# Entry stage of the fused two-block kernel: the token sums of squares are divided between ScalarE and VectorE, and the first weight split and the first residual copies are reordered

A Trainium2 kernel in raw Bass, reviewed for correctness before it was run.

## The reference

~~~python
import jax, jax.numpy as jnp
from jax import lax
import numpy as np
import math
D_MODEL = 1024
BATCH = 1
SEQ = 512
DEPTH = 2
N_HEADS = 16
HEAD_DIM = D_MODEL // N_HEADS
D_FF = -(-8 * D_MODEL // (3 * 256)) * 256
N_A_LAYERS = DEPTH // 2
N_B_LAYERS = DEPTH - N_A_LAYERS
BLOCK = 128
ROPE_THETA = 10000.0
NORM_EPS = 1e-6
DILATED_BRANCHES = ((128, 1), (512, 4), (2048, 16))
def _rmsnorm(h, g):
    hf = h.astype(jnp.float32)
    y = hf * lax.rsqrt(jnp.mean(hf * hf, axis=-1, keepdims=True) + NORM_EPS)
    return (y * g.astype(jnp.float32)).astype(h.dtype)
def _rope(a):
    s, d = a.shape[1], a.shape[3]
    inv_freq = ROPE_THETA ** (-jnp.arange(0, d, 2, dtype=jnp.float32) / d)
    ang = jnp.arange(s, dtype=jnp.float32)[:, None] * inv_freq[None, :]
    cos = jnp.cos(ang)[:, None, :]
    sin = jnp.sin(ang)[:, None, :]
    af = a.astype(jnp.float32)
    a1, a2 = af[..., : d // 2], af[..., d // 2:]
    return jnp.concatenate([a1 * cos - a2 * sin, a2 * cos + a1 * sin], axis=-1).astype(a.dtype)
def _swiglu(h, w_gate, w_up, w_down):
    return (jax.nn.silu(h @ w_gate) * (h @ w_up)) @ w_down
def _stick_breaking(q, k, v):
    b, s, h, d = q.shape
    nq = s // BLOCK
    scale = d ** -0.5
    kh = k.transpose(0, 2, 1, 3)
    vh = v.transpose(0, 2, 1, 3)
    qblk = q.reshape(b, nq, BLOCK, h, d).transpose(1, 0, 3, 2, 4)
    key_pos = jnp.arange(s)
    def one_block(args):
        qb, bi = args
        qpos = bi * BLOCK + jnp.arange(BLOCK)
        strict = key_pos[None, :] < qpos[:, None]
        z = jnp.einsum('bhqd,bhkd->bhqk', qb, kh).astype(jnp.float32) * scale
        log_stay = jnp.where(strict, jax.nn.log_sigmoid(-z), 0.0)
        log_after = lax.cumsum(log_stay, axis=3, reverse=True) - log_stay
        w = jnp.where(strict, jnp.exp(jax.nn.log_sigmoid(z) + log_after), 0.0)
        return jnp.einsum('bhqk,bhkd->bhqd', w, vh.astype(jnp.float32)).astype(q.dtype)
    out = lax.map(one_block, (qblk, jnp.arange(nq)))
    return out.transpose(1, 0, 3, 2, 4).reshape(b, s, h, d)
def _to_blocks(a, r):
    b, s, h, d = a.shape
    n = s // r
    nb = -(-n // BLOCK)
    a = a.reshape(b, n, r, h, d).transpose(0, 2, 3, 1, 4)
    a = jnp.pad(a, ((0, 0), (0, 0), (0, 0), (0, nb * BLOCK - n), (0, 0)))
    return a.reshape(b, r, h, nb, BLOCK, d)
def _from_blocks(a, s):
    b, r, h, nb, blk, e = a.shape
    n = s // r
    a = a.reshape(b, r, h, nb * blk, e)[:, :, :, :n]
    return a.transpose(0, 3, 1, 2, 4).reshape(b, s, h, e)
def _dilated_branch(qb, kb, vb, steps):
    nb = qb.shape[3]
    scale = qb.shape[-1] ** -0.5
    k_prev = jnp.concatenate([jnp.zeros_like(kb[:, :, :, :1]), kb[:, :, :, :-1]], axis=3)
    v_prev = jnp.concatenate([jnp.zeros_like(vb[:, :, :, :1]), vb[:, :, :, :-1]], axis=3)
    k_band = jnp.concatenate([k_prev, kb], axis=4)
    v_band = jnp.concatenate([v_prev, vb], axis=4)
    z = jnp.einsum('brhnqd,brhnkd->brhnqk', qb, k_band).astype(jnp.float32) * scale
    qi = jnp.arange(BLOCK)[:, None]
    kj = jnp.arange(2 * BLOCK)[None, :]
    dist = BLOCK + qi - kj
    key_idx = (jnp.arange(nb)[:, None, None] - 1) * BLOCK + kj[None]
    valid = (dist >= 0)[None] & (dist <= steps)[None] & (key_idx >= 0)
    z = jnp.where(valid, z, -jnp.inf)
    m = jnp.max(z, axis=-1, keepdims=True)
    p = jnp.exp(z - m)
    den = jnp.sum(p, axis=-1, keepdims=True)
    o = jnp.einsum('brhnqk,brhnkd->brhnqd', p, v_band.astype(jnp.float32)) / den
    lse = m + jnp.log(den)
    return o, lse
def _dilated_attention(q, kv_blocks):
    s = q.shape[1]
    outs, lses = [], []
    for (window, r), (kb, vb) in zip(DILATED_BRANCHES, kv_blocks):
        o, lse = _dilated_branch(_to_blocks(q, r), kb, vb, window // r)
        outs.append(_from_blocks(o, s))
        lses.append(_from_blocks(lse, s))
    wts = jax.nn.softmax(jnp.stack(lses, axis=0), axis=0)
    return jnp.sum(wts * jnp.stack(outs, axis=0), axis=0).astype(q.dtype)
def first_inputs(seed: int = 0) -> dict:
    key = jax.random.key(seed)
    ks = jax.random.split(key, 14)
    d, f = D_MODEL, D_FF
    nrm = lambda k, shape, fan: jax.random.normal(k, shape, jnp.float32) * fan ** -0.5
    gain = lambda k, shape: 1.0 + 0.02 * jax.random.normal(k, shape, jnp.float32)
    return {
        "x": jax.random.normal(ks[0], (BATCH, SEQ, d), jnp.float32),
        "norm_mix": gain(ks[1], (DEPTH, d)),
        "w_qkv_a": nrm(ks[2], (N_A_LAYERS, d, 3 * d), d),
        "w_o_a": nrm(ks[3], (N_A_LAYERS, d, d), d),
        "norm_kv": gain(ks[4], (d,)),
        "w_kv": nrm(ks[5], (d, 2 * d), d),
        "w_q_b": nrm(ks[6], (N_B_LAYERS, d, d), d),
        "w_o_b": nrm(ks[7], (N_B_LAYERS, d, d), d),
        "norm_ffn": gain(ks[8], (DEPTH, d)),
        "w_gate": nrm(ks[9], (DEPTH, d, f), d),
        "w_up": nrm(ks[10], (DEPTH, d, f), d),
        "w_down": nrm(ks[11], (DEPTH, f, d), f),
        "norm_final": gain(ks[12], (d,)),
    }
def first_block(x, norm_mix, w_qkv_a, w_o_a, norm_kv, w_kv, w_q_b, w_o_b,
              norm_ffn, w_gate, w_up, w_down, norm_final):
    b, s, d = x.shape
    h = x
    kv_blocks = None
    for layer in range(DEPTH):
        hn = _rmsnorm(h, norm_mix[layer])
        if layer < N_A_LAYERS:
            q, k, v = jnp.split(hn @ w_qkv_a[layer], 3, axis=-1)
            q = q.reshape(b, s, N_HEADS, HEAD_DIM)
            k = k.reshape(b, s, N_HEADS, HEAD_DIM)
            v = v.reshape(b, s, N_HEADS, HEAD_DIM)
            o = _stick_breaking(q, k, v).reshape(b, s, d)
            h = h + o @ w_o_a[layer]
        else:
            j = layer - N_A_LAYERS
            if layer == N_A_LAYERS:
                kv = _rmsnorm(h, norm_kv) @ w_kv
                ks_, vs_ = jnp.split(kv, 2, axis=-1)
                ks_ = _rope(ks_.reshape(b, s, N_HEADS, HEAD_DIM))
                vs_ = vs_.reshape(b, s, N_HEADS, HEAD_DIM)
                kv_blocks = tuple((_to_blocks(ks_, r), _to_blocks(vs_, r))
                                  for (_, r) in DILATED_BRANCHES)
            q = _rope((hn @ w_q_b[j]).reshape(b, s, N_HEADS, HEAD_DIM))
            o = _dilated_attention(q, kv_blocks).reshape(b, s, d)
            h = h + o @ w_o_b[j]
        h = h + _swiglu(_rmsnorm(h, norm_ffn[layer]), w_gate[layer], w_up[layer], w_down[layer])
    return _rmsnorm(h, norm_final)
DEPTH_2 = 1
HG_HEADS = 4
HG_KDIM = 128
HG_VDIM = 128
HG_KWIDTH = HG_HEADS * HG_KDIM
HG_WIDTH = HG_HEADS * HG_VDIM
DA_HEADS = 4
DA_HEAD_DIM = 64
DA_WIDTH = DA_HEADS * 2 * DA_HEAD_DIM
MIX_WIDTH = HG_WIDTH + DA_WIDTH
IN_SIZES = (HG_KWIDTH, HG_KWIDTH, HG_WIDTH, HG_WIDTH, DA_WIDTH, DA_WIDTH, DA_WIDTH)
IN_WIDTH = sum(IN_SIZES)
D_FF_2 = -(-8 * D_MODEL // (3 * 256)) * 256
CHUNK = 64
Q_BLOCK = 128
EPS = 1e-6
N_MOD = 6
def rmsnorm(x, w):
    x32 = x.astype(jnp.float32)
    y = x32 * lax.rsqrt(jnp.mean(x32 * x32, axis=-1, keepdims=True) + EPS)
    return (y * w.astype(jnp.float32)).astype(x.dtype)
def alibi_slopes(n):
    return jnp.asarray(np.array([2.0 ** (-8.0 * (h + 1) / n) for h in range(n)], dtype=np.float32))
def hgrn2(q, f_logit, i, g, lb, gnorm_w):
    B, T, _ = q.shape
    n = T // CHUNK
    f = lb + (1.0 - lb) * jax.nn.sigmoid(f_logit.astype(jnp.float32))
    logf = jnp.log(f)
    k = 1.0 - f
    def heads(t, d):
        return t.reshape(B, n, CHUNK, HG_HEADS, d).transpose(1, 0, 3, 2, 4)
    qc = heads(q.astype(jnp.float32), HG_KDIM)
    kc = heads(k, HG_KDIM)
    vc = heads(i.astype(jnp.float32), HG_VDIM)
    bc = jnp.cumsum(heads(logf, HG_KDIM), axis=3)
    causal = jnp.tril(jnp.ones((CHUNK, CHUNK), dtype=bool))[:, :, None]
    def step(S, inp):
        qb, kb, vb, bb = inp
        o_inter = jnp.einsum('bhtk,bhkv->bhtv', qb * jnp.exp(bb), S)
        rel = bb[:, :, :, None, :] - bb[:, :, None, :, :]
        decay = jnp.exp(jnp.where(causal, rel, -jnp.inf))
        A = jnp.einsum('bhtk,bhsk,bhtsk->bhts', qb, kb, decay)
        o = o_inter + jnp.einsum('bhts,bhsv->bhtv', A, vb)
        blast = bb[:, :, -1:, :]
        S_new = jnp.exp(blast[:, :, 0, :])[..., None] * S + jnp.einsum('bhsk,bhsv->bhkv', kb * jnp.exp(blast - bb), vb)
        return S_new, o
    S0 = jnp.zeros((B, HG_HEADS, HG_KDIM, HG_VDIM), jnp.float32)
    _, o = lax.scan(step, S0, (qc, kc, vc, bc))
    o = o.transpose(1, 0, 3, 2, 4).reshape(B, T, HG_HEADS, HG_VDIM)
    o = rmsnorm(o, gnorm_w) * jax.nn.silu(g.reshape(B, T, HG_HEADS, HG_VDIM).astype(jnp.float32))
    return o.reshape(B, T, HG_WIDTH).astype(q.dtype)
def diff_attention(q, k, v, lam, lambda_init, subln_w):
    B, T, _ = q.shape
    d = DA_HEAD_DIM
    q = q.reshape(B, T, DA_HEADS, 2, d).transpose(0, 2, 3, 1, 4)
    k = k.reshape(B, T, DA_HEADS, 2, d).transpose(0, 2, 3, 1, 4)
    v = v.reshape(B, T, DA_HEADS, 2 * d).transpose(0, 2, 1, 3)
    scale = d ** -0.5
    slopes = alibi_slopes(DA_HEADS)
    pos = jnp.arange(T)
    outs = []
    for blk in range(T // Q_BLOCK):
        lo, hi = blk * Q_BLOCK, (blk + 1) * Q_BLOCK
        qb, kb, vb = q[:, :, :, lo:hi], k[:, :, :, :hi], v[:, :, :hi]
        s = jnp.einsum('bhmqd,bhmkd->bhmqk', qb, kb).astype(jnp.float32) * scale
        dist = (pos[lo:hi, None] - pos[None, :hi]).astype(jnp.float32)
        s = s - (slopes[:, None, None] * dist)[None, :, None]
        s = jnp.where(dist >= 0, s, -jnp.inf)
        p = jax.nn.softmax(s, axis=-1)
        w = p[:, :, 0] - lam * p[:, :, 1]
        outs.append(jnp.einsum('bhqk,bhkv->bhqv', w.astype(v.dtype), vb))
    o = jnp.concatenate(outs, axis=2)
    o = rmsnorm(o, subln_w) * (1.0 - lambda_init)
    return o.transpose(0, 2, 1, 3).reshape(B, T, DA_WIDTH)
def second_inputs(seed: int = 0) -> dict:
    key = jax.random.key(seed)
    ks = jax.random.split(key, 20)
    f32 = jnp.float32
    nrm = lambda k, shape, s: jax.random.normal(k, shape, f32) * s
    return {
        "x": nrm(ks[0], (BATCH, SEQ, D_MODEL), 1.0),
        "c": nrm(ks[1], (BATCH, D_MODEL), 1.0),
        "w_ada": nrm(ks[2], (DEPTH_2, D_MODEL, N_MOD * D_MODEL), 0.5 * D_MODEL ** -0.5),
        "b_ada": nrm(ks[3], (DEPTH_2, N_MOD * D_MODEL), 0.01),
        "norm1_w": 1.0 + nrm(ks[4], (DEPTH_2, D_MODEL), 0.02),
        "w_in": nrm(ks[5], (DEPTH_2, D_MODEL, IN_WIDTH), D_MODEL ** -0.5),
        "hgrn_lb_logits": nrm(ks[6], (DEPTH_2 + 1, HG_KWIDTH), 0.5),
        "hgrn_gnorm_w": 1.0 + nrm(ks[7], (DEPTH_2, HG_VDIM), 0.02),
        "diff_lambda_q1": nrm(ks[8], (DEPTH_2, DA_HEAD_DIM), 0.1),
        "diff_lambda_k1": nrm(ks[9], (DEPTH_2, DA_HEAD_DIM), 0.1),
        "diff_lambda_q2": nrm(ks[10], (DEPTH_2, DA_HEAD_DIM), 0.1),
        "diff_lambda_k2": nrm(ks[11], (DEPTH_2, DA_HEAD_DIM), 0.1),
        "diff_subln_w": 1.0 + nrm(ks[12], (DEPTH_2, 2 * DA_HEAD_DIM), 0.02),
        "w_out": nrm(ks[13], (DEPTH_2, MIX_WIDTH, D_MODEL), MIX_WIDTH ** -0.5),
        "norm2_w": 1.0 + nrm(ks[14], (DEPTH_2, D_MODEL), 0.02),
        "w_ffn_gate": nrm(ks[15], (DEPTH_2, D_MODEL, D_FF_2), D_MODEL ** -0.5),
        "w_ffn_up": nrm(ks[16], (DEPTH_2, D_MODEL, D_FF_2), D_MODEL ** -0.5),
        "w_ffn_down": nrm(ks[17], (DEPTH_2, D_FF_2, D_MODEL), D_FF_2 ** -0.5),
        "final_norm_w": 1.0 + nrm(ks[18], (D_MODEL,), 0.02),
    }
def second_block(x, c, w_ada, b_ada, norm1_w, w_in, hgrn_lb_logits, hgrn_gnorm_w,
              diff_lambda_q1, diff_lambda_k1, diff_lambda_q2, diff_lambda_k2, diff_subln_w,
              w_out, norm2_w, w_ffn_gate, w_ffn_up, w_ffn_down, final_norm_w):
    offs = np.cumsum(IN_SIZES)[:-1].tolist()
    lower_bounds = jnp.cumsum(jax.nn.softmax(hgrn_lb_logits.astype(jnp.float32), axis=0), axis=0)
    h = x
    for l in range(DEPTH_2):
        mod = jax.nn.silu(c) @ w_ada[l] + b_ada[l]
        sh1, sc1, g1, sh2, sc2, g2 = jnp.split(mod[:, None, :], N_MOD, axis=-1)
        u = rmsnorm(h, norm1_w[l]) * (1.0 + sc1) + sh1
        proj = u @ w_in[l]
        hq, hf, hi, hg, aq, ak, av = jnp.split(proj, offs, axis=-1)
        o_hg = hgrn2(hq, hf, hi, hg, lower_bounds[l], hgrn_gnorm_w[l])
        lambda_init = 0.8 - 0.6 * math.exp(-0.3 * l)
        lam = (jnp.exp(jnp.sum(diff_lambda_q1[l].astype(jnp.float32) * diff_lambda_k1[l].astype(jnp.float32)))
               - jnp.exp(jnp.sum(diff_lambda_q2[l].astype(jnp.float32) * diff_lambda_k2[l].astype(jnp.float32)))
               + lambda_init)
        o_da = diff_attention(aq, ak, av, lam, lambda_init, diff_subln_w[l])
        mix = jnp.concatenate([o_hg, o_da.astype(o_hg.dtype)], axis=-1) @ w_out[l]
        h = h + g1 * mix
        u = rmsnorm(h, norm2_w[l]) * (1.0 + sc2) + sh2
        ff = (jax.nn.silu(u @ w_ffn_gate[l]) * (u @ w_ffn_up[l])) @ w_ffn_down[l]
        h = h + g2 * ff
    return rmsnorm(h, final_norm_w)
def setup_inputs(seed=0):
    out = dict(first_inputs(seed))
    for name, value in second_inputs(seed + 1).items():
        if name != "x":
            out[name + "_2"] = value
    return out
def reference(
    x, norm_mix, w_qkv_a, w_o_a, norm_kv, w_kv, w_q_b, w_o_b, norm_ffn, w_gate, w_up, w_down,
    norm_final, c_2, w_ada_2, b_ada_2, norm1_w_2, w_in_2, hgrn_lb_logits_2, hgrn_gnorm_w_2,
    diff_lambda_q1_2, diff_lambda_k1_2, diff_lambda_q2_2, diff_lambda_k2_2, diff_subln_w_2,
    w_out_2, norm2_w_2, w_ffn_gate_2, w_ffn_up_2, w_ffn_down_2, final_norm_w_2,
):
    x = first_block(
        x, norm_mix, w_qkv_a, w_o_a, norm_kv, w_kv, w_q_b, w_o_b, norm_ffn, w_gate, w_up,
        w_down, norm_final,
    )
    return second_block(
        x, c_2, w_ada_2, b_ada_2, norm1_w_2, w_in_2, hgrn_lb_logits_2, hgrn_gnorm_w_2,
        diff_lambda_q1_2, diff_lambda_k1_2, diff_lambda_q2_2, diff_lambda_k2_2, diff_subln_w_2,
        w_out_2, norm2_w_2, w_ffn_gate_2, w_ffn_up_2, w_ffn_down_2, final_norm_w_2,
    )
_drawn_inputs = setup_inputs
def setup_inputs(seed=0):
    import zlib
    import numpy as np
    out = dict(_drawn_inputs(seed))
    spreads = {}
    factors = {'norm_mix': 3.272,
     'norm_kv': 8.0,
     'norm_ffn': 2.922,
     'norm_final': 2.708,
     'b_ada_2': 4.443,
     'norm1_w_2': 7.539,
     'hgrn_gnorm_w_2': 8.0,
     'diff_lambda_k1_2': 4.634,
     'diff_lambda_q2_2': 64.0,
     'diff_lambda_k2_2': 64.0,
     'diff_subln_w_2': 64.0,
     'norm2_w_2': 8.0,
     'final_norm_w_2': 7.678}
    for name, (base, spread) in spreads.items():
        noise = np.random.default_rng([zlib.crc32(name.encode()), seed]).standard_normal(out[name].shape)
        drawn = base * np.exp(spread * noise) if base else spread * noise
        out[name] = __import__('jax').numpy.asarray(drawn.astype(out[name].dtype))
    for name, factor in factors.items():
        out[name] = (out[name] * factor).astype(out[name].dtype)
    return out
~~~

## The kernel before

This version passed the check below.

Parts that the change does not touch are left out, as marked.

~~~python
from contextlib import ExitStack
import concourse.bass as bass
import numpy as np
from concourse import mybir
P = 128
S = 512
D = 1024
KT = D // P
NB = S // P
F = 2816
FT = F // P
PAIRS = 8
HG = 4
EPS = 1e-6
UNIT = KT * P
KIB = 1024
F32 = mybir.dt.float32
F32R = mybir.dt.float32r
BF16 = mybir.dt.bfloat16
U8 = mybir.dt.uint8
ALU = mybir.AluOpType
ACT = mybir.ActivationFunctionType
AX_X = mybir.AxisListType.X
EXP_LN = "natural_log_exp_and_others"
SILU = "silu_and_others"
LEVELS = (64, 32, 16, 8, 4, 2, 1)
EARLY = (6, 7, 2, 3)
EARLY_MIX = (6, 7, 5, 3)
THIRD = (2, 3)
FIRST_PART, REST_PART = (0, 1, 2, 4, 5, 6), (7,)
OFF = (0, 512, 1024, 896)
TRI = 1280
VEC = {}
# ... lines 34 to 40 left out
NVEC = _at
DUO = [(kind, 0) for kind in "fqigvd"]
# ... lines 43 to 45 left out
UNIT_OF = {name: n for n, name in enumerate(DUO)}
BANK_OF = {"f": 7, "q": 6, "i": 7, "g": 6, "v": 7, "d": 6, "k": 6}
SOURCE = {"q": ("recur", 0), "f": ("recur", 1), "i": ("recur", 2), "g": ("recur", 3),
# ... lines 49 to 78 left out
def build(nc, a, out):
    ctx = ExitStack()
    with ctx:
# ... lines 82 to 90 left out
        def sem(name):
            return ctx.enter_context(nc.semaphore(name))
# ... lines 93 to 119 left out
        region = top[0]
        token_sum, token_var, token_log, token_root, token_rstd = (small[:, 34 + 4 * n:38 + 4 * n] for n in range(5))
        spread = [wada[:, :], tmps[:, 0:2].rearrange("p a b -> p (a b)"), tmps[:, 2:4].rearrange("p a b -> p (a b)")]
        diagonal = tmp[4]
        rows = place("rows", [P, NB, D], F32, base + 16 * KIB)
# ... lines 125 to 195 left out
        restart, elog_d, cum, hv, droot, onew = sqsum, tmp[0], tmp[1], tmp[2], tmp[3], tmp[4]
        xin = layout(region)("xin", [P, NB, D], F32)
        ps = ctx.enter_context(nc.psum_tensor("ps", [P, 8, S], F32))
        tri_ps = [ps[:, 3 * i:3 * i + 3, :].rearrange("p b n -> p (b n)")[:, 0:TRI] for i in range(2)]
# ... lines 200 to 204 left out
        before, used = 0, [0] * 4
        for name, count, body, ring in (("qkv", 8, 3, 3), ("o_a", 2, 4, 4), ("gu0", 11, 4, 4), ("down0", 4, 6, 3),
                                        ("qkvb", 8, 3, 3), ("o_b", 2, 4, 4), ("gu1", 11, 4, 4), ("down1", 4, 6, 3),
                                        ("duo", 1, len(DUO), 4), ("mix", 2, 4, 4),
# ... lines 209 to 218 left out
        U = {u.name: u for u in phases}
# ... lines 220 to 224 left out
        def load_units(sp, at1):
            for u in phases:
# ... lines 227 to 253 left out
                if u.first == 0 or u.name == "o_b":
                    for j in range(u.body):
                        if u.first == 0 and j == 1:
                            for b in (1, 3):
                                sp.wait_ge(x_in[b], 16)
                        if u.name == "o_b" and j == 1:
                            swap_halves(sp, at1, PAIRS - 2, 1)
# ... lines 261 to 270 left out
        def ahead(u, t, j, end):
            if end and u.last and j + 2 >= u.body:
                return None
            return (t, j + 2) if j + 2 < u.body else (t + 1, j + 2 - u.body)
        def split_hi(act, u, pos, freed=2):
            if pos is None:
                return
# ... lines 278 to 280 left out
            wait(act, mm_done, u.number(t, j) - freed)
            act.activation(whi[:, s, 0:n], raw[:, s, 0:n], ACT.Copy).then_inc(hi_done, 1)
        def split_lo(eng, u, pos, in_turn=False):
            if pos is None:
                return
            t, j = pos
            s, n = u.slot(j), u.widths[j] * P
            eng.wait_ge(hi_done, u.number(t, j) + 1)
            if in_turn:
                eng.wait_ge(lo_done, u.number(t, j))
            eng.tensor_tensor(wlo[:, s, 0:n], raw[:, s, 0:n], whi[:, s, 0:n].bitcast(F32),
                              ALU.subtract).then_inc(lo_done, 1)
        def product(pe, u, t, j, bank, hi, lo, k0=0, start=True, stop=True, ready=None, midway=None, part=None,
                    late=None, read=None):
            pe.wait_ge(lo_done, u.number(t, j) + 1)
            s, n = u.slot(j), u.widths[j]
            for k in range(n) if part is None else part:
                w = slice(k * P, (k + 1) * P)
                if k == 5 and midway is not None:
                    midway()
                if k == n - 1 and late is not None:
                    late()
                if callable(ready):
                    ready(k0 + k)
                elif ready is not None:
                    wait(pe, ready, k0 + k + 1)
                pe.matmul(ps[:, bank], whi[:, s, w], hi[:, k0 + k], start=start and k == 0, stop=False)
                pe.matmul(ps[:, bank], whi[:, s, w], lo[:, k0 + k], start=False, stop=False)
                mm = pe.matmul(ps[:, bank], wlo[:, s, w], hi[:, k0 + k], start=False,
                               stop=stop and k == n - 1)
                if read is not None and k < n - 1:
                    mm.then_inc(read, 1)
            if k == n - 1:
                mm.then_inc(mm_done, 1)
        def hold(eng, signal, value):
            wait(eng, signal, value)
            if not isinstance(value, int):
                eng.sem_inc(held[eng], 1)
        def column(name, k, n=1):
            at = VEC[name][0]
            return vec[:, bass.ds(k + at, n)] if not isinstance(k, int) else vec[:, at + k:at + k + n]
        const_in = sem("const_in")
        stick_in = sem("stick_in")
        short = sem("short")
        x_in = [sem(f"x_in{b}") for b in range(NB)]
        vec_in = sem("vec_in")
        e_squared, e_root, e_rstd, e_total = sem("e_squared"), sem("e_root"), sem("e_rstd"), sem("e_total")
        e_hi, e_lo, e_copied = sem("e_hi"), sem("e_lo"), sem("e_copied")
        in_t = sem("in_t")
        out_in = sem("out_in")
        f_ready, f_turned, f_moved = sem("f_ready"), sem("f_turned"), sem("f_moved")
        f_late, f_early = sem("f_late"), sem("f_early")
        f_sum, f_rstd, f_root = Since(e_total, 3), Since(e_rstd, 10 + NB), Since(e_root, 4)
        class Residual:
            sems = [sem(f"r_{n}") for n in ("h_new", "x_hi", "x_lo", "squared", "added", "total", "root", "rstd")]
            counts = [0] * 8
            def __init__(self, summed=True, scaled=True, alone=True, added=KT):
                (self.h_new,
                 self.x_hi,
                 self.x_lo,
                 self.squared,
                 self.added,
                 self.total,
                 self.root,
                 self.rstd,
                 ) = (Since(s, n) for s, n in zip(Residual.sems, Residual.counts))
                more = (KT * summed, KT * scaled, KT * scaled, KT * alone, (added + 1) * alone, 1 * alone, 2, 4)
                Residual.counts = [n + m for n, m in zip(Residual.counts, more)]
        r0a, r0f = Residual(), Residual()
        r1a, r1f = Residual(), Residual(alone=False)
        r2a, r2f = Residual(added=KT - 1), Residual(scaled=False)
        def residual_hi(act, r, m, gain):
            if not isinstance(m, int) or m >= 2:
                wait(act, r.added, m)
            hold(act, r.h_new, m + 1)
            if gain is None:
                return
            act.activation(xh[:, m], h[:, m], ACT.Copy, scale=column(gain, m)).then_inc(r.x_hi.sem, 1)
        def raw_hi(act, r, m, scale):
            act.activation(xh[:, m], h[:, m], ACT.Copy, scale=scale[:, bass.ds(m, 1)]).then_inc(r.x_hi.sem, 1)
        def raw_lo(dve, r, m, scale):
            wait(dve, r.x_hi, m + 1)
            dve.scalar_tensor_tensor(xl[:, m], h[:, m], scale[:, bass.ds(m, 1)], xh[:, m].bitcast(F32),
                                     ALU.mult, ALU.subtract).then_inc(r.x_lo.sem, 1)
        def shift_high(act, n):
            act.wait_ge(ada_out, (1, 4)[n])
            act.activation(shifts[n][:, :, 0], mod[:, 24 * n:24 * n + KT], ACT.Copy).then_inc(shift_hi, 1)
        def shift_low(dve, n):
            dve.wait_ge(shift_hi, n + 1)
            dve.tensor_tensor(shifts[n][:, :, 1], mod[:, 24 * n:24 * n + KT], shifts[n][:, :, 0].bitcast(F32),
                              ALU.subtract).then_inc(shift_lo, 1)
        def shift_products(pe, u, n, bank):
            pe.wait_ge(shift_lo, n + 1)
            for j in range(2):
                pe.wait_ge(lo_done, u.number(0, j) + 1)
# ... lines 376 to 389 left out
        def residual_sq(act, r, m, par):
            act.activation(sq[par][:, :], h[:, m], ACT.Square).then_inc(r.squared.sem, 1)
        def residual_lo(dve, r, m, gain):
            if gain is None:
# ... lines 394 to 581 left out
        def res_act(act, u, r, gain, rooted=True, begun=0, ada=None, raw=None, extra=None, sooner=False):
            per = 1 if u.body == 4 else 3
            def body(t, end=False):
                for j in range(u.body):
                    if begun == 2 and sooner and leading(t):
                        if j % 2 == 0:
                            split_hi(act, u, (1, j // 2), freed=3)
                    elif not leading(t) or j >= begun:
                        split_hi(act, u, ahead(u, t, j, end))
                    if extra is not None and end and j == u.body - 1:
                        extra()
# ... lines 593 to 613 left out
        def res_dve(dve, u, r, gain, modulation=None, ada=None, regain=None, refined=True, put_off=False, begun=0, banks=EARLY,
                    raw=None, extra=None, sooner=False):
            per = 1 if u.body == 4 else 3
            def body(t, end=False):
                for j in range(u.body):
                    if begun == 2 and sooner and leading(t):
                        if j % 2 == 0:
                            split_lo(dve, u, (1, j // 2))
                    elif not leading(t) or j >= begun:
                        split_lo(dve, u, ahead(u, t, j, end))
                    if extra is not None and end and j == u.body - 1:
                        extra()
# ... lines 626 to 704 left out
        def ffn_act(act, u, f, raw=False):
            def body(t):
                for j in range(4):
                    early = raw and leading(t) and j < 2
                    if not early:
                        split_hi(act, u, ahead(u, t, j, False))
                    if j % 2:
                        i = j // 2
# ... lines 713 to 725 left out
        def ffn_dve(dve, u, f, scaled=True, raw=False):
            def body(t):
                for j in range(4):
                    early = raw and leading(t) and j < 2
                    if not early:
                        split_lo(dve, u, ahead(u, t, j, False))
                    if j % 2:
                        i = j // 2
# ... lines 734 to 840 left out
        def twin_squares_act(act, u, r, raw):
            def body(t, end=False):
                for j in range(u.body):
                    split_hi(act, u, ahead(u, t, j, end))
                    if end and j == u.body - 1:
                        split_hi(act, U["duo"], (0, 2), freed=8)
                    ada_scale(act, 1, t, j)
                    if j % 3 == 2:
# ... lines 849 to 851 left out
                        if not isinstance(m, int) or m >= 2:
                            act.wait_ge(twin_added, m * 2 - 2)
                        act.activation(plain[not first], h[:, m], ACT.Square).then_inc(twin_squared, 1)
                        act.activation(gained[not first], h[:, m], ACT.Square, scale=column("final1", m)).then_inc(twin_squared, 1)
                        raw_hi(act, r, m, raw)
            for t in range(u.count):
# ... lines 858 to 863 left out
        def twin_dve(dve, r):
# ... lines 865 to 868 left out
            dve.scalar_tensor_tensor(twin[:, :], ps[:, 6], 1.0 / D, var[:, :], ALU.mult, ALU.add).then_inc(twin_var.sem, 1)
            split_lo(dve, U["duo"], (0, 3))
            wait(dve, twin_root, 2)
            wait(dve, twin_var, 2)
# ... lines 873 to 936 left out
        def soft_act(act, s, vtk, pr):
            def a_(t):
                for i in range(2):
# ... lines 940 to 945 left out
                    for b in range(NB):
                        w = (NB - b) * P
                        at = 4 * i + b
                        act.activation(pr[i][:, OFF[b]:OFF[b] + w], pr[i][:, OFF[b]:OFF[b] + w], ACT.Exp,
                                       bias=negpeak[:, at:at + 1], accum_out=mass[:, at:at + 1])\
                           .then_inc(s.exped, 1)
            return a_
# ... lines 953 to 993 left out
        def _(sp):
            for b in range(0, NB, 2):
                sp.dma_start(xin[:, b, :], a["x"][0, b * P:(b + 1) * P, :]).then_inc(x_in[b], 16)
            load_units(sp, at1)
            for b in range(NB):
# ... lines 999 to 1001 left out
            sp.wait_ge(out_in, 16 * NB)
        @block.gpsimd
        def _(pool):
            pool.memset(ones[:, :], 1.0).then_inc(filled, 1)
            pool_squares(pool, r0a, None)
            pool_squares(pool, r0f, r0a, ada=0)
            pool.wait_ge(mm_done, U["qkvb"].first)
            for buffer, name in ((sine[:, :], "sine"), (cosine, "cosine"), (dilated, "dilated")):
                pool.dma_start(buffer, a[name]).then_inc(at1.loaded, 16)
            pool.wait_ge(at1.loaded, 48)
            pool_squares(pool, r1a, r0f)
            twin_squares_pool(pool)
            u = U["duo"]
            wait(pool, twin_total, 2)
            staged = levels[:, 6:8, :].rearrange("p a b -> p (a b)")
            pool.dma_start(restart[:, :], a["restart"]).then_inc(tables_in, 16)
            pool.dma_start(staged, a["levmask"]).then_inc(tables_in, 16)
            for t in range(2):
                pool.dma_start(alibi[t][:, :], a["alibi"][:, t, :]).then_inc(alibi_in[t], 16)
            pool.wait_ge(tables_in, 32)
            pool.tensor_copy(levmask[:, :, :].rearrange("p a b -> p (a b)"), staged).then_inc(masks_in, 1)
            pool.wait_ge(ada_sum, 48)
            pool.memset(amat[:, :, :], 0.0).then_inc(cleared, 1)
            for t in range(HG):
                pool.wait_ge(duo_out, UNIT_OF["q", t] + 1)
                pool.wait_ge(rc.exp, 9 * t + 1)
                wait(pool, rc.cross, t)
                pool.tensor_tensor(qch, hq[:, :], elog_d, ALU.mult).then_inc(rc.qch, 1)
                for kind in "vd":
                    split_lo(pool, u, ahead(u, 0, UNIT_OF[kind, t], False), in_turn=True)
                if 1 <= t < HG - 1:
                    pool.wait_ge(df.masked, 8 * t)
                    pool.dma_start(alibi[(t + 1) % 2][:, :], a["alibi"][:, t + 1, :]).then_inc(alibi_in[(t + 1) % 2], 16)
            pool.wait_ge(rc.scan, HG)
            pool_squares(pool, r2a, None, tiles=KT - 1)
            pool_squares(pool, r2f, r2a, tiles=KT - 1)
        @block.scalar
        def _(act):
            gains = VEC["mix0"][1]
            act.dma_start(vec[:, 0:gains], a["vectors"][:, 0:gains]).then_inc(const_in, 16)
            act.dma_start(ident[:, :], a["ident"]).then_inc(const_in, 16)
            for b in range(1, NB, 2):
                act.dma_start(xin[:, b, :], a["x"][0, b * P:(b + 1) * P, :]).then_inc(x_in[b], 16)
            act.dma_start(vec[:, gains:NVEC], a["vectors"][:, gains:NVEC]).then_inc(vec_in, 16)
            act.dma_start(causal[:, :], a["causal"]).then_inc(stick_in, 16)
            act.dma_start(tri[:, :], a["negtri"]).then_inc(stick_in, 16)
            act.preload_act_table_set(EXP_LN)
            for b in range(NB):
                act.wait_ge(x_in[b], 16)
                if b == 3:
                    act.wait_ge(e_squared, 1)
                act.activation(spread[b % 3], xin[:, b, :], ACT.Square, accum_out=token_sum[:, b:b + 1])\
                   .then_inc(e_squared, 1)
            act.wait_ge(const_in, 32)
            def entry_copy(m):
                act.wait_ge(e_lo, m + 1)
                act.activation(h[:, m], ps[:, entry_bank(m)], ACT.Copy).then_inc(e_copied, 1)
            for m in range(KT):
                act.wait_ge(in_t, m + 1)
                act.activation(xh[:, m], ps[:, entry_bank(m)], ACT.Copy, scale=column("mix0", m)).then_inc(e_hi, 1)
                if m in (0, 4):
                    split_hi(act, U["qkv"], (0, m // 4))
                if m in (2, 3):
                    entry_copy(m - 2)
                if m == 5:
                    act.wait_ge(e_rstd, 1)
                    act.activation(token_log, token_var, ACT.Ln).then_inc(e_root, 1)
                    act.wait_ge(e_root, 1)
                    act.activation(token_root, token_log, ACT.Exp, scale=-0.5).then_inc(e_root, 1)
            for m in range(2, KT):
                entry_copy(m)
            act.wait_ge(vec_in, 16)
            act.wait_ge(filled, 1)
            setup_act(act)
            u = U["qkv"]
            def stage_ag(t, following):
                soft_plus(t, 0)
                act.wait_ge(v_turned, t + 1)
                wait(act, pv_done, t)
                act.activation(vtok[:, :, :].rearrange("p a b -> p (a b)"), ps[:, 7], ACT.Copy)\
                   .then_inc(v_tok, 1)
                soft_plus(t, 1)
                for i in range(2):
                    act.wait_ge(stay_done, 6 * t + 3 * (i + 1))
                    act.activation(stay_hi[i], stay[i][:, :], ACT.Copy).then_inc(stay_cut, 1)
                for j in range(3):
                    following_hi(following, j)
                if following is None:
                    split_hi(act, U["o_a"], (0, 2))
            def soft_plus(t, i):
                n = 2 * t + (i + 1)
                if i == 0:
                    act.wait_ge(z_done, n)
                    act.activation(elog[0][:, :], tri_ps[0], ACT.Abs).then_inc(z_abs, 1)
                    act.wait_ge(z_abs, t + 1)
                    act.activation(elog[0][:, :], elog[0][:, :], ACT.Exp, scale=-1.0).then_inc(z_exp, 1)
                else:
                    act.wait_ge(z_neg, 2 * t + 2)
                    act.activation(elog[1][:, :], elog[1][:, :], ACT.Exp).then_inc(z_exp, 1)
                act.wait_ge(z_exp, n)
                act.activation(elog[i][:, :], elog[i][:, :], ACT.Ln, bias=1.0).then_inc(z_log, 1)
            def following_hi(t, j):
                if t is not None:
                    split_hi(act, u, ahead(u, t, j, False))
            def stage_g(t):
                for j in range(3):
                    split_hi(act, u, ahead(u, t, j, False))
            def stage_b(t):
                for i in range(2):
                    act.wait_ge(cum_done, 2 * t + (i + 1))
                    act.activation(wexp[i][:, :], tri_ps[i], ACT.Exp).then_inc(w_done, 1)
# ... lines 1113 to 1122 left out
            for m in range(KT):
                act.activation(yh[:, m], h[:, m], ACT.Copy, scale=column("kv", m)).then_inc(y_hi, 1)
                if m == 4:
                    root(act, r0f)
                    split_hi(act, U["qkvb"], (0, 2))
            u = U["qkvb"]
            def rope_hi(t):
                for j in range(3):
                    if not leading(t) or j:
                        split_hi(act, u, ahead(u, t, j, False))
                if leading(t):
                    act.wait_ge(at1.out, 2)
# ... lines 1135 to 1142 left out
            def soft_a(t):
                soften(t)
                if closing(t):
                    split_hi(act, U["o_b"], (0, 2))
            pipelined(act, u, soft_a, rope_hi, lambda t: output_hi(at1, t), PAIRS)
            res_act(act, U["o_b"], r1a, "ffn1", begun=1)
# ... lines 1149 to 1152 left out
            twin_squares_act(act, U["down1"], r1f, scale1)
            split_hi(act, U["duo"], (0, 3), freed=3)
            twin_root_act(act)
            u = U["duo"]
# ... lines 1157 to 1164 left out
            def high(kind, t):
                split_hi(act, u, ahead(u, 0, UNIT_OF[kind, t], False))
            def unit_out(kind, t, function, dst, **more):
                act.wait_ge(mm_done, u.number(0, UNIT_OF[kind, t]) + 1)
                bank = 3 if (kind, t) == ("d", 0) else BANK_OF[kind]
                act.activation(dst, ps[:, bank], function, **more).then_inc(duo_out, 1)
            def head_square(m, bank):
                act.wait_ge(valued, m + 1)
                wait(act, hn.lo, m)
                act.activation(onew, ps[:, bank], ACT.Square).then_inc(hn.squared, 1)
                act.activation(oraw[:, :], ps[:, bank], ACT.Copy).then_inc(hn.copied, 1)
            def head_root(m):
# ... lines 1177 to 1209 left out
            def weights_of(t, i):
                act.wait_ge(df.peaked, 2 * t + (2 - i))
                for b in range(NB):
                    w = slice(OFF[b], OFF[b] + (NB - b) * P)
                    at = 4 * i + b
                    act.activation(dprob[i][:, w], dprob[i][:, w], ACT.Exp, bias=negpeak[:, at:at + 1],
                                   accum_out=mass[:, at:at + 1]).then_inc(df.exped, 1)
            for t in range(-1, HG):
                n = t + 1
# ... lines 1219 to 1276 left out
                elif t >= 0:
                    split_hi(act, U["mix"], (0, 2))
                    split_hi(act, U["mix"], (0, 3), freed=3)
                if t >= 0:
                    head_root(2 * t)
# ... lines 1282 to 1308 left out
                    decays(n, 5)
                    high("v", n)
                    act.wait_ge(turned, 2 * n + 1)
                    unit_out("v", n, ACT.Copy, hv)
                    decays(n, 6)
                    decays(n, 7)
                if t >= 0:
                    head_square(2 * t + 1, 3)
                if more:
                    high("d", n)
                    wait(act, df.scored, 8 * n)
                    unit_out("d", n, ACT.Copy, qd[:, :], scale=0.125)
                    token_out(2 * n + 1, 5, vtok3)
            head_root(2 * HG - 1)
            head_hi(2 * HG - 1, 2 * HG - 1)
            res_act(act, U["mix"], r2a, None, begun=2, rooted=False, raw=scale2, sooner=True,
                    extra=lambda: split_hi(act, U["gu2"], (0, 2), freed=3))
            split_hi(act, U["gu2"], (0, 3), freed=3)
            root(act, r2a)
            modulate_act(act, "2", 24, (tmp[0], tmp[1]), U["gu2"])
            ffn_act(act, U["gu2"], f2, raw=True)
            act.preload_act_table_set(EXP_LN)
            u = U["down2"]
            for n in range(u.count * u.body):
                t, j = n // u.body, n % u.body
                split_hi(act, u, ahead(u, t, j, t == u.count - 1))
                if j % 3 == 2:
                    m = n // 3
                    if m >= 2:
                        wait(act, r2f.added, m)
                    wait(act, r2f.h_new, m + 1)
                    residual_sq(act, r2f, m, m % 2)
                    act.activation(gain_h[:, m], h[:, m], ACT.Copy, scale=column("final2", m)).then_inc(f_ready, 1)
                    if m == 4:
                        act.wait_ge(f_turned, 4)
                        for b in range(NB):
                            act.activation(rows[:, b, 0:S], ps[:, 2 + b], ACT.Copy).then_inc(f_moved, 1)
            wait(act, f_rstd, 1)
            act.activation(last_log, last_var, ACT.Ln).then_inc(f_root.sem, 1)
            wait(act, f_root, 1)
            act.activation(last_root, last_log, ACT.Exp, scale=-0.5).then_inc(f_root.sem, 1)
            wait(act, f_rstd, 4)
            act.wait_ge(f_moved, NB)
            for b in range(NB):
                act.activation(rows[:, b, 0:S], rows[:, b, 0:S], ACT.Copy, scale=last_rstd[:, b:b + 1]).then_inc(f_early, 1)
        @block.vector
        def _(dve):
            dve.wait_ge(const_in, 32)
            dve.wait_ge(filled, 1)
            dve.wait_ge(e_squared, NB)
            dve.tensor_scalar(token_var, token_sum, 1.0 / D, EPS, ALU.mult, ALU.add).then_inc(e_rstd, 1)
            for m in range(KT):
                dve.wait_ge(e_hi, m + 1)
                dve.scalar_tensor_tensor(xl[:, m], ps[:, entry_bank(m)], column("mix0", m), xh[:, m].bitcast(F32),
                                         ALU.mult, ALU.subtract).then_inc(e_lo, 1)
                if m in (0, 4):
                    split_lo(dve, U["qkv"], (0, m // 4))
            dve.wait_ge(e_root, 2)
            dve.wait_ge(e_rstd, 1)
            dve.tensor_tensor(token_var, token_var, token_root, ALU.mult).then_inc(e_rstd, 1)
            dve.wait_ge(e_rstd, 2)
            dve.scalar_tensor_tensor(token_var, token_var, -0.5, token_root, ALU.mult, ALU.mult).then_inc(e_rstd, 1)
            dve.wait_ge(e_rstd, 3)
            dve.scalar_tensor_tensor(token_rstd, token_var, 1.5, token_root, ALU.add, ALU.mult).then_inc(e_rstd, 1)
            dve.wait_ge(e_rstd, 4)
            for b in range(NB):
                dve.tensor_scalar(diagonal[:, b * P:(b + 1) * P], ident[:, :], token_rstd[:, b:b + 1], None, ALU.mult)\
                   .then_inc(e_rstd, 1)
            dve.wait_ge(stick_in, 32)
            dve.tensor_copy(identb[:, :], ident[:, :]).then_inc(short, 1)
            dve.tensor_copy(causalb[:, :], causal[:, :]).then_inc(short, 1)
            dve.tensor_copy(negtri[:, :], tri[:, :]).then_inc(short, 1)
            dve.tensor_scalar(negones[:, :], ones[:, :], -1.0, None, ALU.mult).then_inc(short, 1)
            dve.scalar_tensor_tensor(negabove[:, :], ones[:, :], -1.0, tri[:, :], ALU.mult, ALU.subtract).then_inc(short, 1)
            dve.wait_ge(e_total, 1)
            dve.tensor_copy(rstd[:, :], ps[:, 7]).then_inc(e_rstd, 1)
            dve.wait_ge(vec_in, 16)
            setup_dve(dve)
            dve.wait_ge(e_rstd, 5 + NB)
            u = U["qkv"]
            def stage_ag(t, following):
                dve.wait_ge(z_done, 2 * t + 2)
                dve.tensor_scalar(stay[1][:, :], tri_ps[1], 0.0, None, ALU.max).then_inc(z_neg, 1)
                dve.wait_ge(z_neg, 2 * t + 1)
                dve.scalar_tensor_tensor(elog[1][:, :], stay[1][:, :], -2.0, tri_ps[1], ALU.mult, ALU.add).then_inc(z_neg, 1)
                for i in range(2):
                    dve.wait_ge(z_log, 2 * t + (i + 1))
                    if i == 0:
                        dve.scalar_tensor_tensor(stay[0][:, :], tri_ps[0], 0.0, elog[0][:, :], ALU.max, ALU.add)\
                           .then_inc(stay_done, 1)
                    else:
                        dve.tensor_tensor(stay[1][:, :], stay[1][:, :], elog[1][:, :], ALU.add).then_inc(stay_done, 1)
                    for b in (2, 1):
                        n = S - (b + 1) * P
                        own, behind = OFF[b] + P, OFF[b + 1]
                        dve.wait_ge(stay_done, 6 * t + (3 * i + 3 - b))
                        dve.tensor_tensor(stay[i][:, own:own + n], stay[i][:, own:own + n], stay[i][:, behind:behind + n],
                                          ALU.add).then_inc(stay_done, 1)
                    if i == 0 and following is not None:
                        evacuate(following, 0)
                for i in range(2):
                    dve.wait_ge(stay_cut, 2 * t + (i + 1))
                    dve.tensor_tensor(stay_lo[i], stay[i][:, :], stay_hi[i].bitcast(F32), ALU.subtract)\
                       .then_inc(stay_rest, 1)
                if following is not None:
                    split_lo(dve, u, ahead(u, following, 0, False))
                    evacuate(following, 1)
                    split_lo(dve, u, ahead(u, following, 1, False))
                    split_lo(dve, u, ahead(u, following, 2, False))
                    evacuate(following, 2)
                else:
                    split_lo(dve, U["o_a"], (0, 2))
            def stage_g(t):
                for j in range(3):
                    split_lo(dve, u, ahead(u, t, j, False))
                    evacuate(t, j)
            def evacuate(t, j):
# ... lines 1426 to 1467 left out
            def rope_g(t):
                if not leading(t):
                    split_lo(dve, u, ahead(u, t, 0, False))
                dve.wait_ge(mm_done, u.number(t, 0) + 1)
                wait(dve, at1.roped, 2 * t)
                dve.scalar_tensor_tensor(tmp[0][:, :], ps[:, 6], 0.125, rstd[:, :], ALU.mult, ALU.mult)\
                   .then_inc(at1.out, 1)
                if leading(t):
                    split_lo(dve, u, ahead(u, t, 0, False))
                if leading(t):
                    dve.wait_ge(at1.loaded, 48)
# ... lines 1479 to 1482 left out
                dve.tensor_tensor(tmp[3][:, :], tmp[0][:, :], cosine, ALU.mult).then_inc(at1.cosined, 1)
                split_lo(dve, u, ahead(u, t, 1, False))
                dve.wait_ge(mm_done, u.number(t, 1) + 1)
                dve.tensor_tensor(tmp[1][:, :], ps[:, 7], rstd[:, :], ALU.mult).then_inc(at1.out, 1)
# ... lines 1487 to 1491 left out
                if not leading(t):
                    split_lo(dve, u, ahead(u, t, 2, False))
                dve.wait_ge(mm_done, u.number(t, 2) + 1)
                wait(dve, at1.turned, t)
                dve.tensor_tensor(tmp[2][:, :], ps[:, 6], rstd[:, :], ALU.mult).then_inc(at1.out, 1)
                turn(t, 1, krot)
                if leading(t):
                    split_lo(dve, u, ahead(u, t, 2, False))
            peaks, shares = soft_dve(dve, at1, dilated, prob)
            def soft_a(t):
# ... lines 1502 to 1504 left out
                if closing(t):
                    split_lo(dve, U["o_b"], (0, 2))
            def rope_b(t):
                dve.wait_ge(at1.hi, t + 1)
# ... lines 1509 to 1520 left out
            u = U["duo"]
            res_dve(dve, U["down1"], r1f, None, ada=1, refined=False, raw=scale1, extra=lambda: split_lo(dve, u, (0, 2)))
            twin_dve(dve, r1f)
            wait(dve, twin_var, 5)
# ... lines 1525 to 1537 left out
            def low(kind, t):
                split_lo(dve, u, ahead(u, 0, UNIT_OF[kind, t], False), in_turn=kind == "f")
            def head_var(m, bank):
                dve.wait_ge(hn.total, m + 1)
# ... lines 1542 to 1666 left out
            for t in range(-1, HG):
# ... lines 1668 to 1686 left out
                if t >= 0:
                    split_lo(dve, u, ahead(u, 0, UNIT_OF["k", t], False), in_turn=not more)
                if t >= 1:
                    head_lo(2 * t - 1, HG + t - 1)
# ... lines 1691 to 1710 left out
                elif t >= 0:
                    mix_shares(t)
                    head_var(2 * t, 3)
                    split_lo(dve, U["mix"], (0, 2), in_turn=True)
                    split_lo(dve, U["mix"], (0, 3))
                if t >= 0 and more:
                    low("i", n)
# ... lines 1718 to 1745 left out
            res_dve(dve, U["mix"], r2a, None, modulation=16, regain="final1", begun=2, banks=EARLY_MIX, refined=False,
                    raw=scale2, sooner=True, extra=lambda: split_lo(dve, U["gu2"], (0, 2)))
            refine_var(dve, r2a, 7)
            split_lo(dve, U["gu2"], (0, 3))
            refine_rest(dve, r2a)
            wait(dve, r2a.rstd, 4)
# ... lines 1752 to 1770 left out
        def _(pe):
            pe.wait_ge(const_in, 32)
            pe.wait_ge(filled, 1)
            for b in range(NB):
                pe.wait_ge(x_in[b], 16)
                for m in range(KT):
                    mm = pe.transpose(ps[:, entry_bank(m), b * P:(b + 1) * P], xin[:, b, m * P:(m + 1) * P], ident[:, :])
                    if b == NB - 1:
                        mm.then_inc(in_t, 1)
            u = U["qkv"]
            def stage_g(t, part=(0, 1, 2)):
                for j in part:
# ... lines 1783 to 2125 left out
def constants():
# ... lines 2127 to 2135 left out
    return {
# ... lines 2137 to 2140 left out
        "cosine": np.tile(np.cos(angle), (4, 1)),
        "sine": np.tile(np.sin(angle), (4, 1)),
# ... lines 2143 to 2149 left out
def kernel(**inputs):
# ... lines 2151 to 2153 left out
    i = {k: np.asarray(v) for k, v in inputs.items()}
    qkv, kv, w_in, W = i["w_qkv_a"][0], i["w_kv"], i["w_in_2"][0], HG * P
    arrays = {
        "x": i["x"],
        "vectors": vectors(i),
        "qkv": interleave(tiles(qkv[:, 2 * D:]), tiles(qkv[:, :D]), tiles(qkv[:, D:2 * D])),
        "o_a": tiles(i["w_o_a"][0]),
        "gu0": interleave(tiles(i["w_gate"][0]), tiles(i["w_up"][0])),
# ... lines 2162 to 2176 left out
    for name, v in arrays.items():
        arrays[name] = v = np.ascontiguousarray(v)
        aps[name] = nc.dram_tensor(f"in_{name}", v.shape, _mybir.dt.from_np(v.dtype), kind="ExternalInput").ap()
    out = nc.dram_tensor("out_0", (1, S, D), F32, kind="ExternalOutput").ap()
# ... lines 2181 to 2184 left out
~~~

## The change

ScalarE used to square all four token blocks of `xin` before it could start draining the transposed input from PSUM. Blocks 0 and 1 stay on ScalarE, while blocks 2 and 3 go to VectorE, otherwise idle there, as a fused multiply and row sum with its own semaphore `late_squared`. The high and low split of the first `qkv` weight unit moves ahead of the eight-tile entry loop. The first two copies into `h` are re-spaced, so ScalarE reaches the entry tiles sooner and the first products can start earlier.

~~~diff
--- before.py
+++ after.py
@@ -324,8 +324,9 @@
         short = sem("short")
         x_in = [sem(f"x_in{b}") for b in range(NB)]
         vec_in = sem("vec_in")
         e_squared, e_root, e_rstd, e_total = sem("e_squared"), sem("e_root"), sem("e_rstd"), sem("e_total")
+        late_squared = sem("late_squared")
         e_hi, e_lo, e_copied = sem("e_hi"), sem("e_lo"), sem("e_copied")
         in_t = sem("in_t")
         out_in = sem("out_in")
         f_ready, f_turned, f_moved = sem("f_ready"), sem("f_turned"), sem("f_moved")
@@ -1045,25 +1046,24 @@
             act.dma_start(vec[:, gains:NVEC], a["vectors"][:, gains:NVEC]).then_inc(vec_in, 16)
             act.dma_start(causal[:, :], a["causal"]).then_inc(stick_in, 16)
             act.dma_start(tri[:, :], a["negtri"]).then_inc(stick_in, 16)
             act.preload_act_table_set(EXP_LN)
-            for b in range(NB):
+            for b in range(2):
                 act.wait_ge(x_in[b], 16)
-                if b == 3:
-                    act.wait_ge(e_squared, 1)
-                act.activation(spread[b % 3], xin[:, b, :], ACT.Square, accum_out=token_sum[:, b:b + 1])\
+                act.activation(spread[b], xin[:, b, :], ACT.Square, accum_out=token_sum[:, b:b + 1])\
                    .then_inc(e_squared, 1)
             act.wait_ge(const_in, 32)
+            split_hi(act, U["qkv"], (0, 0))
             def entry_copy(m):
                 act.wait_ge(e_lo, m + 1)
                 act.activation(h[:, m], ps[:, entry_bank(m)], ACT.Copy).then_inc(e_copied, 1)
             for m in range(KT):
                 act.wait_ge(in_t, m + 1)
                 act.activation(xh[:, m], ps[:, entry_bank(m)], ACT.Copy, scale=column("mix0", m)).then_inc(e_hi, 1)
-                if m in (0, 4):
-                    split_hi(act, U["qkv"], (0, m // 4))
-                if m in (2, 3):
-                    entry_copy(m - 2)
+                if m == 4:
+                    split_hi(act, U["qkv"], (0, 1))
+                if m in (1, 4):
+                    entry_copy(m // 4)
                 if m == 5:
                     act.wait_ge(e_rstd, 1)
                     act.activation(token_log, token_var, ACT.Ln).then_inc(e_root, 1)
                     act.wait_ge(e_root, 1)
@@ -1352,18 +1352,25 @@
             for b in range(NB):
                 act.activation(rows[:, b, 0:S], rows[:, b, 0:S], ACT.Copy, scale=last_rstd[:, b:b + 1]).then_inc(f_early, 1)
         @block.vector
         def _(dve):
+            for b in (2, 3):
+                dve.wait_ge(x_in[b], 16)
+                wait(dve, late_squared, b - 2)
+                dve.tensor_tensor_reduce(spread[2], xin[:, b, :], xin[:, b, :], 1.0, 0.0, ALU.mult, ALU.add,
+                                         token_sum[:, b:b + 1]).then_inc(late_squared, 1)
             dve.wait_ge(const_in, 32)
             dve.wait_ge(filled, 1)
-            dve.wait_ge(e_squared, NB)
+            dve.wait_ge(e_squared, 2)
+            dve.wait_ge(late_squared, 2)
             dve.tensor_scalar(token_var, token_sum, 1.0 / D, EPS, ALU.mult, ALU.add).then_inc(e_rstd, 1)
+            split_lo(dve, U["qkv"], (0, 0))
             for m in range(KT):
                 dve.wait_ge(e_hi, m + 1)
                 dve.scalar_tensor_tensor(xl[:, m], ps[:, entry_bank(m)], column("mix0", m), xh[:, m].bitcast(F32),
                                          ALU.mult, ALU.subtract).then_inc(e_lo, 1)
-                if m in (0, 4):
-                    split_lo(dve, U["qkv"], (0, m // 4))
+                if m == 4:
+                    split_lo(dve, U["qkv"], (0, 1))
             dve.wait_ge(e_root, 2)
             dve.wait_ge(e_rstd, 1)
             dve.tensor_tensor(token_var, token_var, token_root, ALU.mult).then_inc(e_rstd, 1)
             dve.wait_ge(e_rstd, 2)
~~~

## The check

The check is the build for the chip, then a run in the instruction-level simulator with its race detector on. The run must end, and the outputs must be finite and agree with the reference within bounds. The ways it can end:

A. it passes
B. a data race: two accesses to the same memory (SBUF, PSUM or DRAM) that nothing orders, a PSUM bank conflict among them
C. a semaphore race: a wait that different increments can meet, or an increment or clear that is not ordered with a wait and can change what the wait sees
D. deadlock or hang: instructions wait on each other for ever, whether the build finds the cycle, the simulator stops, or the run times out
E. NaN or inf turns up in an output or on the way
F. wrong values: finite, but they differ from the reference by more than the check allows
G. a read of memory that was never written or still holds another tile's data, or an access out of bounds
H. the build refuses the kernel: no space, an operand or instruction that the hardware rules do not allow, or a check of the builder such as low-precision accumulation
I. the chip stops the program with an error

## The review, before the run

**Sum buffers.** ScalarE writes `token_sum` columns 0 and 1, and VectorE writes columns 2 and 3. The reader is `dve.tensor_scalar(token_var, token_sum, ...)`, behind `dve.wait_ge(e_squared, 2)` and `dve.wait_ge(late_squared, 2)`. Each semaphore has one incrementing engine and receives exactly two increments here, so each wait needs both. The removed `act.wait_ge(e_squared, 1)` guarded block 3 reusing `wada`; no block reuses it now.

**Scratch.** `spread[0]` and `spread[1]` are written once each by ScalarE. Both VectorE reductions write `spread[2]`. The second is held by `wait(dve, late_squared, b - 2)`, which asks for 1 at b=3 and must be a no-op for 0 at b=2. The same helper already takes non-positive values in `split_hi`. `diagonal` is `tmp[4]`, outside `tmps[:, 0:4]`.

**Later reuse of `xin`, `tmps` and `wada`.** The old order ran through VectorE's wait on all squares and then the first `e_rstd` increment. The new reads and writes finish before that same increment. ScalarE picks it up at `act.wait_ge(e_rstd, 1)`, so later users keep the same edge.

**Input arrival.** VectorE waits for `x_in[2]` and `x_in[3]` at 16 each, one DMA per semaphore. PE reads the same blocks, which is read against read.

**First weight unit.** `split_hi(act, U["qkv"], (0, 0))` needs only the loaded raw unit; `number - 2` is negative, so nothing must be freed. SP holds back only from `j == 1`, and only for `x_in[1]` and `x_in[3]`. `split_lo` for (0, 0) waits for `hi_done` 1, which ScalarE now gives before the entry loop. Unit (0, 1) follows at `m == 4` on both engines, so `hi_done` and `lo_done` still rise in unit order. The split can now precede the transposes. That would matter only if `whi` or `wlo` overlaid `xin`; the old split at m=0 already ran while tiles 1 to 7 of block 3 were still to be transposed, so an overlay is unlikely.

**Deadlock trace.** VectorE's prefix waits only on DMAs, `filled` and two ScalarE squares. ScalarE at m=1 has raised `e_hi` to 2, then `entry_copy(0)` waits for `e_lo` 1, which needs only `e_hi` 1. At m=4, `e_hi` is 5 and `hi_done` 2 before `entry_copy(1)` waits for `e_lo` 2. At m=5, `e_rstd` 1 comes before VectorE's loop. `m // 4` gives 0 then 1, and the tail copies 2 to 7, so `e_copied` still receives eight increments in order.

**PSUM.** Each [128, 512] fp32 tile fills one bank, by the Trainium skill's "PSUM — Partial Sum Buffer". For each tile, ScalarE's read, VectorE's read and ScalarE's copy are chained by `e_hi` and `e_lo`. Moving `entry_copy(0)` to m=1 keeps `act.wait_ge(e_lo, m + 1)`, so the two engines do not meet in a bank.

**Shapes and numerics.** All three reduction operands are [128, 1024] starting at partition 0, the accumulator is [128, 1], and sums are fp32. Scale 1.0, seed 0.0, multiply then add is a sum of squares. `e_rstd` counts are unchanged, so `Since(e_rstd, 10 + NB)` remains valid.

**Least trusted place.** It is the `tensor_tensor_reduce` call: its positional order `1.0, 0.0, ALU.mult, ALU.add, token_sum[...]` and its acceptance by the build cannot be confirmed from the visible lines. Next is a possible omitted wait on `e_squared` above 2, which would hang. The shown engines have none, and the buffers need none. One extra semaphore is a small risk against the 256 on the core, of which some are reserved.

Chances: A 0.85, B 0.03, C 0.01, D 0.03, E 0.01, F 0.02, G 0.01, H 0.03, I 0.01.

Forecast: A

## The result

The version passed the check. It also gave the right result on a Trainium2 chip.

## An earlier try

An earlier version of this change failed with a data race:

~~~text
PsumBankConflict: PSUM bank conflict (core 0): DVE READ(ps) and the earlier Activation READ(ps) both use PSUM bank 6, partitions 0-31, and nothing orders them: the earlier instruction is Activation instruction #12 and engine DVE is only synchronized with Activation instructions through #11. Two engines may not access one 2048-byte PSUM bank within the same 32-partition quadrant at the same time, reads included and whether or not their bytes overlap (here partitions 0-127 on Activation and 0-127 on DVE): the bank is one single-ported RAM per partition and the hardware does not arbitrate. On trn2 the NEFF runs to completion and NRT reports TRAINIUM_NC_ERROR_TYPE_PSUM_COLLISION (NRT_EXEC_COMPLETED_WITH_ERR, code 1004), a colliding read can return corrupted data and a colliding Activation or DVE write is mostly dropped; measured for every pairing of a PE write, an Activation read or write and a DVE read or write in one block, clean across quadrants and across banks. Order the two with a semaphore wait, or put them on different banks. (neuron-cc's scheduler fences such pairs, in a pass concourse does not run; Tile serializes the accesses to each PSUM bank.)
[cut]
~~~

From that version to this one:

~~~diff
--- before.py
+++ after.py
@@ -1048,26 +1048,27 @@
             act.dma_start(tri[:, :], a["negtri"]).then_inc(stick_in, 16)
             act.preload_act_table_set(EXP_LN)
             for b in range(2):
                 act.wait_ge(x_in[b], 16)
                 act.activation(spread[b], xin[:, b, :], ACT.Square, accum_out=token_sum[:, b:b + 1])\
                    .then_inc(e_squared, 1)
             act.wait_ge(const_in, 32)
             split_hi(act, U["qkv"], (0, 0))
             def entry_copy(m):
+                act.wait_ge(e_lo, m + 1)
                 act.activation(h[:, m], ps[:, entry_bank(m)], ACT.Copy).then_inc(e_copied, 1)
             for m in range(KT):
                 act.wait_ge(in_t, m + 1)
                 act.activation(xh[:, m], ps[:, entry_bank(m)], ACT.Copy, scale=column("mix0", m)).then_inc(e_hi, 1)
                 if m == 4:
                     split_hi(act, U["qkv"], (0, 1))
-                if m in (0, 3):
-                    entry_copy(m // 3)
+                if m in (1, 4):
+                    entry_copy(m // 4)
                 if m == 5:
                     act.wait_ge(e_rstd, 1)
                     act.activation(token_log, token_var, ACT.Ln).then_inc(e_root, 1)
                     act.wait_ge(e_root, 1)
                     act.activation(token_root, token_log, ACT.Exp, scale=-0.5).then_inc(e_root, 1)
             for m in range(2, KT):
                 entry_copy(m)
             act.wait_ge(vec_in, 16)
             act.wait_ge(filled, 1)
~~~

## Which parts matter

Each of these was run through the same check:

- the change without its part at lines 1049 to 1056 (from `for b in range(NB):`) of the kernel before: failed with a data race ("RaceCondition: Single-core race (core 0) / WRITE(tmps_64) without proper synchronization with prior op WRITE(tmps_64) which is DVE instruction #1, but this WRITE is only synchronized with DVE instructions through #0. / Prior Instruction I-3164 : DVE TENSOR_TENSOR_REDUCE wait:S[x_in2]>=16 out=[dt.float32@tmps_64_set+1024:[[2560, 128], [1, 1024]], dt.float32@small_62_set+36:[[96, 128], [1, 1]]] in=[dt.float32@xin_121_set+2048:[[4096, 128], [1, 1024]], dt.float32@xin_121_set+2048:[[4096, 128], [1, 1024]], 0, 1] isa_opcode=174 verify=True op_name=TENSOR_TENS")
- the change without its part at lines 1356 to 1360 (from `dve.wait_ge(const_in, 32)`) of the kernel before: deadlocked ("DeadlockException: Deadlock detected! / simulate(): machine quiescent with 27 timeline(s) still parked — deadlock: /   core 0 I-10984: parked on SemWait { wait: SyncWait { sync_type: semaphore, id: 109, ant_name: Some("lo_done"), wait_mode: sem_ge_reg, wait_value: None, wait_reg: Some("SP_tmp_139") }, receive_overhead_ns: 0 }")

## Why

**The two PSUM readers of each entry tile.** This place decides the result. For tile m, ScalarE reads `ps[:, entry_bank(m)]` to make `xh`, VectorE reads the bank to make `xl`, and ScalarE reads it again in `entry_copy(m)`. The first pair is ordered by `dve.wait_ge(e_hi, m + 1)`. The second pair is ordered only by `act.wait_ge(e_lo, m + 1)` inside `entry_copy`.

The earlier try left that line out and called the copy at `m in (0, 3)`. After `e_hi`, VectorE's read and ScalarE's copy were then free to meet in one bank. The detector reported exactly that pair, a DVE READ against an Activation READ in bank 6, with DVE synchronized only through the Activation instruction just before. A copy that directly follows the `xh` read of its own tile fits that report. The line that maps tiles to banks is left out, but of these copies only the one at m=0 directly follows the `xh` read of its own tile, so tile 0 fits.

**What the restored wait costs in order.** Waiting for `e_lo` could itself hang if VectorE needed something ScalarE gives later. VectorE reaches `e_lo` 1 after `split_lo(dve, U["qkv"], (0, 0))`, which needs `hi_done` 1. ScalarE's `split_hi` of (0, 0) stands before its loop, and `e_hi` 1 comes at m=0, so both precede `entry_copy(0)` at m=1. At m=4, `e_hi` 5 and the split of (0, 1) precede `entry_copy(1)`. Had the (0, 0) high split stood after `entry_copy(0)`, the two engines would have waited for each other (not run).

**Scratch for the squares.** ScalarE now writes only `spread[0]` and `spread[1]`, and VectorE writes `spread[2]`. The run that kept ScalarE's old four-block loop beside VectorE's reductions failed with an unordered WRITE(tmps_64) against the VectorE reduction that waits on `x_in2`. Leaving that loop unchanged beside the reductions therefore fails; the run also lacked the early (0, 0) high split, which does not touch this scratch. The second reduction reuses `spread[2]` behind `wait(dve, late_squared, b - 2)`; a version without that wait was not run.

**Counts.** `e_squared` now gets two increments and `late_squared` two, and the reader waits for two of each. The run without VectorE's part at the top deadlocked. There `dve.wait_ge(e_squared, NB)` asks for 4, while the printed ScalarE code gives 2. That wait stands before every VectorE split and before the entry loop, so VectorE would stop there, waiting on increments that ScalarE never makes. `lo_done` would then never rise, which agrees with the parked wait on `lo_done` in the message. That run also lacked the early (0, 0) low split, enough by itself to leave `lo_done` one short. It does not separate the two causes, and the message does not name VectorE's wait.

**Statistic to next operation.** The Trainium skill's "VectorE: DVE Perf Modes" says that the drain after a VectorE operation does not make a same-engine read after a write safe; a semaphore does. `dve.wait_ge(late_squared, 2)` covers `token_sum` columns 2 and 3.

**The reduction's operands.** The race message prints them: scratch at `tmps` +1024, the sum at `small` +36, both inputs at `xin` +2048, each 128 by 1024. These are `spread[2]`, `token_sum` column 2 and block 2. Both inputs start at the same partition. The passing values settle the argument order.

**Not settled.** No timing is printed. Whether the early weight split or the new copy positions matter to correctness was not tested apart.

## On a chip

The simulator's detector found no unordered pair of accesses in a PSUM bank; on silicon, by the Trainium skill's "PSUM — Partial Sum Buffer", the hardware does not arbitrate, and a collision can end the run with an error status and return wrong data. Here the reported right result on a Trainium2 chip adds direct evidence for this version, though nothing shown says how many runs that was.

## The review in hindsight

The forecast was right, and the deciding step was the PSUM paragraph: "Moving `entry_copy(0)` to m=1 keeps `act.wait_ge(e_lo, m + 1)`, so the two engines do not meet in a bank." The earlier try, without this line and with the copies at m=0 and m=3, failed the check. The scratch paragraph also held: the run with the old ScalarE loop raced on the buffer it named.

One step was incomplete. "VectorE's prefix waits only on DMAs, `filled` and two ScalarE squares" omits the wait on `hi_done` in the moved `split_lo`, and "which needs only `e_hi` 1" repeats the omission for `e_lo` 1. The review closes this elsewhere, under the first weight unit. The place it trusted least, the reduction call, was harmless: the build accepted it, and the operands of the one printed call match the intended block.

## What to carry to other kernels

When a copy out of PSUM is moved closer to the first read of the same bank, find the wait that separates it from the other engine's read; two reads with nothing between them fail just as a read and a write do. When work is divided between engines, change both sides together: the old owner must stop writing the scratch that the new owner uses, unless the two are ordered; every wait on the old count that asks for more than is still incremented must fall to that, and the reader must also be ordered after the new owner's work, here by a wait for its count. Then trace the moved waits once on each engine in code order, to see that what each needs can be given before that wait passes.
